# A change to a kernel

A Trainium2 kernel in raw Bass. Each change is traced through the code before it is run; then its result is given, and at the end why.

## The inputs

From the reference program:

~~~python
D_MODEL = 1024
BATCH = 1
SEQ = 256
DEPTH = 2
GRID_W = 64
CTX_LEN = 256
N_MIXERS = 2
N_HEADS = 16
N_KV_HEADS = 4
HEAD_DIM = D_MODEL // N_HEADS
GROUP = N_HEADS // N_KV_HEADS
Q_DIM = N_HEADS * HEAD_DIM
KV_DIM = N_KV_HEADS * HEAD_DIM
WINDOW = 128
BLOCK = 128
ROPE_THETA = 10000.0
ROPE_QUARTER = HEAD_DIM // 4
CONV_WIDTH = 3
D_FF = 2816
N_MOD = 9
RMS_EPS = 1e-6
NEG_INF = -1e30
HALF_STEP = 0.5
DEPTH_2 = 1
HEAD_DIM_2 = 64
ROPE_DIM = HEAD_DIM_2 // 4
ROPE_THETA_2 = 500000.0
NORM_EPS = 1e-6
ATTN_SCALE = HEAD_DIM_2 ** -0.5
NSA_HEADS = 8
NSA_GROUPS = 2
NSA_REP = NSA_HEADS // NSA_GROUPS
CMP_LEN = 32
CMP_STRIDE = 16
CMP_HIDDEN = 256
SEL_BLOCK = 64
SEL_TOPN = 8
WINDOW_2 = 512
WIN_QBLOCK = 128
NSA_QCHUNK = 64
MOBA_HEADS = 8
MOBA_BLOCK = 256
MOBA_TOPK = 3
MOBA_QCHUNK = 16
PAD_MULT = 256
D_FF_2 = ((-(-8 * D_MODEL // 3)) + 255) // 256 * 256
PLE_DIM = 256
IN_COLS = sum(IN_SPLITS)
IN_CUTS = tuple(int(c) for c in np.cumsum(IN_SPLITS)[:-1])
def setup_inputs(seed=0):
    out = dict(first_inputs(seed))
    for name, value in second_inputs(seed + 1).items():
        if name != "x":
            out[name + "_2"] = value
    return out
def setup_inputs(seed=0):
    import zlib
    import numpy as np
    out = dict(_drawn_inputs(seed))
    spreads = {}
    factors = {'attn_sink': 8.0,
     'nsa_q_gain_2': 7.18,
     'nsa_kc_gain_2': 8.0,
     'nsa_ks_gain_2': 8.0,
     'nsa_kw_gain_2': 8.0,
     'nsa_pe_k_2': 8.0,
     'nsa_pe_v_2': 3.951,
     'moba_q_gain_2': 7.178,
     'moba_k_gain_2': 8.0,
     'g_ple_2': 3.98}
    for name, (base, spread) in spreads.items():
        noise = np.random.default_rng([zlib.crc32(name.encode()), seed]).standard_normal(out[name].shape)
        drawn = base * np.exp(spread * noise) if base else spread * noise
        out[name] = __import__('jax').numpy.asarray(drawn.astype(out[name].dtype))
    for name, factor in factors.items():
        out[name] = (out[name] * factor).astype(out[name].dtype)
    return out
~~~

## The kernel

This version passes the check below. Parts that the changes do not touch are left out, as marked.

~~~python
from contextlib import ExitStack
import concourse.bass as bass
from concourse import mybir
F32 = mybir.dt.float32
F32R = mybir.dt.float32r
I32 = mybir.dt.int32
ALU = mybir.AluOpType
ACT = mybir.ActivationFunctionType
ENG = mybir.EngineType
P = 128
D = 1024
NC = D // P
S = 256
T2 = 2 * S
D_FF = 2816
FFN_HALVES = (12, 10)
assert sum(FFN_HALVES) * P == D_FF
N_MOD = 9
HD = 64
EPS = 1e-6
CREDIT = 2
UNIT = 2048
NEG = -1e30
TWO_PI_HI = 6.28125
TWO_PI_MID = 0.0019350051879882812
TWO_PI_LO = 3.019916050561733e-07
PI_SAFE = 3.1415925
class Count:
    def __init__(self, nc, name):
        self.sem = nc.alloc_semaphore(name)
        self.n = 0
    def inc(self, ins, by=1):
        ins.then_inc(self.sem, by)
        self.n += by
        return self.n
def wait(eng, count, value=None):
    value = count.n if value is None else value
    if not isinstance(value, int) or value > 0:
        eng.wait_ge(count.sem, value)
def build(nc, t, out, vec_at):
    pe, dve, act, sp, pool = nc.tensor, nc.vector, nc.scalar, nc.sync, nc.gpsimd
    mem = ExitStack()
    def sb(name, shape, dt=F32, stack=None):
        return (stack or mem).enter_context(nc.sbuf_tensor(name, list(shape), dt))
# ... lines 45 to 47 left out
    swap2 = sb("swap2", [P, P])
    ident, ones, head_ones, swap1 = (mats[:, j, :] for j in range(4))
# ... lines 50 to 53 left out
    gate_tmp = sb("gate_tmp", [P, 2, T2])
    prod = sb("prod", [P, 2, T2])
    sq = sb("sq", [P, 2, T2])
# ... lines 57 to 61 left out
    ps_g = mem.enter_context(nc.psum_tensor("ps_g", [P, 4, 512], F32))
    ps_s = mem.enter_context(nc.psum_tensor("ps_s", [P, 4, 512], F32))
    def vec(name, j=0, n=1):
        a = vec_at[name] + j
        return vecs[:, a:a + n]
    loaded = [Count(nc, f"loaded{j}") for j in range(2)]
    split_hi = Count(nc, "split_hi")
    split_lo = Count(nc, "split_lo")
    unit_done = Count(nc, "unit_done")
    evac = Count(nc, "evac")
# ... lines 72 to 74 left out
    consts_in = Count(nc, "consts_in")
    v_ = Count(nc, "vector_steps")
    a_ = Count(nc, "scalar_steps")
    p_ = Count(nc, "tensor_steps")
    g_ = Count(nc, "pool_steps")
    mod_loaded = [Count(nc, f"mod_loaded{j}") for j in range(2)]
    mod_done = Count(nc, "mod_done")
    mod_kept = Count(nc, "mod_kept")
# ... lines 83 to 86 left out
    def V(ins):
        return v_.inc(ins)
    def A(ins):
        return a_.inc(ins)
    def PEs(ins):
        return p_.inc(ins)
# ... lines 93 to 106 left out
    class Phase:
        def __init__(self, w, n_units, elems, pe_unit, empty, finish=None, pool=None, mods=False):
# ... lines 109 to 135 left out
        def split(self, ul, slot):
            u = self.u0 + ul
            half = self.elems // 2
            wait(act, loaded[slot], (u - slot) * 8 + 16)
            wait(act, unit_done, u - 1)
            for n in range(2):
                cols = slice(n * half, (n + 1) * half)
                act.activation(w_hi[slot][:, cols], w_raw[slot][:, cols], ACT.Copy).then_inc(split_hi.sem, 1)
            for n in range(2):
                cols = slice(n * half, (n + 1) * half)
                wait(dve, split_hi, 2 * u + n + 1)
                dve.tensor_tensor(w_lo[slot][:, cols], w_raw[slot][:, cols], w_hi[slot][:, cols].bitcast(F32),
                                  ALU.subtract).then_inc(split_lo.sem, 1)
        def multiply(self):
            g0 = N_FIRST + mod_kept.n
            def body(i, ready=None):
                for j in range(self.slots):
                    u = self.u0 + 2 * i + j
                    wait(pe, split_lo, 2 * u + 2)
                    wait(pe, evac, CREDIT + u - 1)
                    self.pe_unit(2 * i + j, j, ready if j == 0 else None).then_inc(unit_done.sem, 1)
                    if self.mods:
                        mod_sum(g0 + 2 * i + j, 1 - j)
            body(0, self.ready)
# ... lines 160 to 169 stand in the diff
                if self.finish is not None:
# ... lines 171 to 177 stand in the diff
                        slot_work(2 * i + j, j, self, 2 * i + 2 + j)
            split_hi.n = split_lo.n = 2 * (self.u0 + self.n)
# ... lines 180 to 186 stand in the diff
                        for j in range(2):
                            self.pool(2 * i + j, j)
                else:
                    for j in range(self.slots):
                        self.pool(j, j)
                sq_made.n += self.n
                sq_added.n += self.n
            evac.n = CREDIT + self.u0 + self.n
# ... lines 195 to 200 stand in the diff
    N_FIRST = 2 * NC + 1
# ... lines 202 to 207 stand in the diff
    mod_sb = sb("mod_sb", [P, N_MODS, 2])
    cond = sb("cond", [P, NC, 2])
    b_mod = vecs[:, vec_at["b_mod"]:vec_at["b_mod"] + 2 * N_MODS].rearrange("p (m s) -> p m s", s=2)
    def mod_load(g, slot):
        if isinstance(g, int) and g == N_FIRST + 1:
            wait(sp, v_, first_mods)
        wait(sp, mod_step, STEPS * (g - N_FIRST - 1))
        sp.dma_start(mod_raw[slot][:], t["w_mod"][g]).then_inc(mod_loaded[slot].sem, 16)
# ... lines 216 to 230 left out
    def mod_products(g, slot):
        wait(dve, mod_loaded[slot], (g - N_FIRST - 1 - slot) * 8 + 16)
        wait(dve, mod_done, SUMMED + g - N_FIRST - 1)
        accumulate(slot, mod_raw[slot][:], mod_step, STEPS * (g - N_FIRST))
    def mod_sum(g, slot):
        wait(pe, mod_step, STEPS * (g - N_FIRST + 1))
        wait(pe, mod_kept, g - N_FIRST - 1)
        partition_sum(2 + slot, 0, slot).then_inc(mod_done.sem, 1)
    def mod_keep(g, slot):
        wait(dve, mod_done, SUMMED + g - N_FIRST + 1)
        dve.tensor_tensor(mod_sb[:, g, :], ps_s[:, 2 + slot, 0:2], b_mod[:, g, :], ALU.add).then_inc(mod_kept.sem, 1)
# ... lines 242 to 251 left out
        ready = []
# ... lines 253 to 273 left out
    ring = [gate_tmp[:, 0, :], gate_tmp[:, 1, :], prod[:, 0, :], prod[:, 1, :]]
# ... lines 275 to 302 left out
    def norm_in(h_hi, h_lo, streams, scale, shift=None):
        T = S * streams
        r = rstd_from_sums(T)
        wait(dve, out_lo)
        wait(dve, evac)
        wait(dve, v_)
        wait(dve, a_)
        parts = [slice(S * s, S * s + S) for s in range(streams)]
        multiplied, high, low = [], [], []
        def multiply(c):
            if c >= 4:
                wait(dve, v_, low[c - 4])
            if shift is not None:
                ins = dve.tensor_tensor(ring[c % 4][:, 0:T], x[:, c, 0:T], r, ALU.mult)
            else:
                ins = dve.scalar_tensor_tensor(ring[c % 4][:, 0:T], x[:, c, 0:T], scale(c, 0), r, ALU.mult, ALU.mult)
            multiplied.append(V(ins))
        def to_high(c):
            buf = ring[c % 4]
            wait(act, v_, multiplied[c])
            if shift is not None:
                for s, cols in enumerate(parts):
                    A(act.activation(buf[:, cols], buf[:, cols], ACT.Identity, bias=shift(c, s), scale=scale(c, s)))
                wait(act, a_)
            high.append(A(act.activation(h_hi[:, c, 0:T], buf[:, 0:T], ACT.Copy)))
        def to_low(c):
            wait(dve, a_, high[c])
            low.append(V(dve.tensor_tensor(h_lo[:, c, 0:T], ring[c % 4][:, 0:T], h_hi[:, c, 0:T].bitcast(F32),
                                           ALU.subtract)))
        multiply(0)
        for c in range(NC + 1):
            if c + 1 < NC:
                multiply(c + 1)
            if c < NC:
                to_high(c)
            if c > 0:
                to_low(c - 1)
        return lambda k: wait(pe, v_, low[k])
    def norm_out(streams, scale):
        T = S * streams
# ... lines 343 to 352 left out
        def multiply(c):
            buf = ring[c % 4][:, 0:T]
# ... lines 355 to 363 stand in the diff
        for c in range(NC):
            if c + 1 < NC:
# ... lines 366 to 372 left out
    PARTS = ((0, 0), (0, 1), (1, 0))
    def features(acts, kc, mt, T, k0=0):
        def unit(ul, slot, ready=None):
# ... lines 376 to 387 left out
        def unit(ul, slot, ready=None):
# ... lines 389 to 399 left out
        def empty(ul, u, slot):
            wait(act, unit_done, u + 1)
            wait(act, evac, CREDIT + u - 1)
            act.activation(gate_tmp[:, slot, 0:T], ps_g[:, 2 * slot, 0:T], func).then_inc(gate_made.sem, 1)
            wait(dve, gate_made, made + ul + 1)
            wait(dve, out_lo, lo + ul - 1)
            dve.tensor_tensor(prod[:, slot, 0:T], gate_tmp[:, slot, 0:T], ps_g[:, 2 * slot + 1, 0:T],
                              ALU.mult).then_inc(evac.sem, 1)
# ... lines 408 to 415 left out
        def empty(ul, u, slot):
            wait(act, unit_done, u + 1)
            act.activation(dst[:, bass.ds(ul * mt, mt), 0:T], ps_g[:, 2 * slot:2 * slot + mt, 0:T],
                           func).then_inc(evac.sem, 1)
        return empty
    def add_to(dst, T, mt=1):
        def empty(ul, u, slot):
            wait(dve, unit_done, u + 1)
            d = dst[:, bass.ds(ul * mt, mt), 0:T]
            dve.tensor_tensor(d, d, ps_g[:, 2 * slot:2 * slot + mt, 0:T], ALU.add).then_inc(evac.sem, 1)
# ... lines 426 to 454 left out
    def ffn_first(w_gu, acts, hid, streams, mods=False):
        return Phase(t[w_gu], FFN_HALVES[0], UNIT, features(acts, NC, 2, S * streams),
                     *gated_split(hid, S * streams, ACT.Silu), mods=mods)
    def ffn(gu0, w_gu, w_down, acts, hid, streams, following, mods=False, into=None):
        T = S * streams
        n0, n1 = FFN_HALVES
# ... lines 461 to 472 left out
        dn0.ready = hidden(n0)
# ... lines 474 to 476 left out
        dn1 = Phase(t[w_down + "b"], NC, n1 * P, features(hid, n1, 1, T), add_to(dst, T, 1),
                    *sum_squares(dst, T, 1), mods=mods)
# ... lines 479 to 485 stand in the diff
    h = [sb(f"h{j}", [P, NC, T2], F32R, b1) for j in range(2)]
# ... lines 487 to 493 stand in the diff
    with ExitStack() as early:
        by_four = [y[:].rearrange("p a (b n) -> p (a b) n", n=P).rearrange("p (m k) n -> p m k n", m=4)]
        by_four += [sb(f"w_mod{j}", [P, 4, NC, P], F32, early)[:] for j in range(3)]
        first_mods = mod_first(by_four)
    hid = [sb(f"hid{j}", [P, FFN_HALVES[0], T2], F32R, b1) for j in range(2)]
    def mod_at(layer, k):
        a = (layer * N_MOD + k) * NC
        return mod_sb[:, a:a + NC, :]
# ... lines 502 to 504 left out
    def adaln(layer, k, n, weight, streams):
        def before():
# ... lines 507 to 514 stand in the diff
                                       ALU.mult, ALU.mult))
            norm_out(streams, lambda c, s: ab[:, 1, c, s:s + 1])
        return before, after
    first = ffn_first("gu00", h, hid, 2, True)
# ... lines 519 to 524 left out
    before, after = adaln(0, 0, 0, 0.5, 2)
    first.ready = before()
# ... lines 527 to 552 left out
    def conv_layer(c1, following):
        before, after = adaln(0, 3, 2, 1.0, 2)
        c1.ready = before()
# ... lines 556 to 575 left out
        c3 = Phase(t["conv_out"], NC // 2, UNIT, features(hid, NC, 2, T2), keep(y, T2), *sum_squares(y, T2, 2),
                   mods=True)
        c2.run(c3)
        out_hi.n += NC // 2
        out_lo.n += NC // 2
# ... lines 581 to 587 stand in the diff
    after()
    first = conv_layer(first, lambda: ffn_first("gu01", h, hid, 2, True))
    before, after = adaln(0, 6, 4, 0.5, 2)
    first.ready = before()
    first = ffn(first, "gu01", "dn01", h, hid, 2, lambda: ffn_first("gu10", h, hid, 2, True), True)
    after()
    before, after = adaln(1, 0, 0, 0.5, 2)
    first.ready = before()
# ... lines 596 to 599 left out
    def kv_first():
        units = features(h, NC, 2, T2), tokens(h, 4)
        dst = k_raw, v_tok.rearrange("p (a b) n -> p a (b n)", a=2)
        def kv_keep(ul, u, slot):
            wait(act, unit_done, u + 1)
            act.activation(dst[slot], ps_g[:, 2 * slot:2 * slot + 2, :], ACT.Copy).then_inc(evac.sem, 1)
# ... lines 606 to 616 stand in the diff
    sem_e = Count(nc, "item_exp")
    sem_r = Count(nc, "item_normed")
    sem_t = Count(nc, "item_turned")
    sem_c = Count(nc, "item_copied")
    sem_o = Count(nc, "item_out")
# ... lines 622 to 627 stand in the diff
        for i, it in enumerate(items):
            if it["close"]:
                tiles_done[i] = len(order)
# ... lines 631 to 646 stand in the diff
                sem_m.inc(dve.tensor_scalar(stats[:, 1, i:i + 1], stats[:, 0, i:i + 1], -0.125, None, ALU.mult))
            else:
                sem_m.inc(dve.tensor_scalar(stats[:, 1, i:i + 1], stats[:, 0, i:i + 1], -0.125,
                                            it["neg_sink"], ALU.mult, ALU.min))
        def s_exp(i):
# ... lines 652 to 658 stand in the diff
                ins = act.activation(stats[:, 3, i:i + 1], it["sink"], ACT.Exp, bias=stats[:, 1, i:i + 1])
            sem_e.inc(ins)
        def s_norm(i):
            it = items[i]
            n = it["n"]
            wait(dve, sem_e, b_e + i + 1)
            if it["sink"] is not None:
                V(dve.tensor_tensor(stats[:, 2, i:i + 1], stats[:, 2, i:i + 1], stats[:, 3, i:i + 1], ALU.add))
# ... lines 667 to 673 stand in the diff
                sem_r.inc(dve.tensor_scalar(p, p, stats[:, 4, i:i + 1], it["weight"], ALU.mult, ALU.mult))
# ... lines 675 to 687 stand in the diff
            it = items[i]
            n = it["n"]
            w = min(P, n)
            m = -(-n // P) * P
# ... lines 692 to 698 stand in the diff
            w = min(P, n)
            wait(pe, sem_c, b_c + i + 1)
# ... lines 701 to 710 left out
        def s_keep(i):
# ... lines 712 to 717 left out
            wait(dve, a_)
            sem_k.inc(dve.tensor_tensor(o_dst[1][:, tile, 0:S], ps_s[:, n % 2, 0:S],
# ... lines 720 to 722 left out
        for e in (a_, evac):
# ... lines 724 to 732 stand in the diff
    def attn_layer(kv, following):
        before, after = adaln(1, 3, 2, 1.0, 2)
        kv.ready = before()
        yf = y[:].rearrange("p a b -> p (a b)")
        q = yf[:, 0:8 * S].rearrange("p (a n) -> p a n", a=8)
        k = yf[:, 8 * S:12 * S].rearrange("p (a n) -> p a n", a=2)
# ... lines 739 to 744 stand in the diff
        wo = Phase(t["attn_o"], NC // 2, UNIT, features(hid, NC, 2, S), keep(y, S), *sum_squares(y, S, 2))
        qp.run(wo)
        wait(pe, evac)
        wait(dve, evac)
        wait(dve, consts_in)
# ... lines 750 to 780 left out
        first = following()
# ... lines 782 to 784 left out
    first = attn_layer(first, lambda: ffn_first("gu11", h, hid, 1))
    before, after = adaln(1, 6, 4, 0.5, 1)
    first.ready = before()
    first = ffn(first, "gu11", "dn11", h, hid, 1, lambda: Phase(t["w_in_a"], 8, UNIT, None, None))
    after()
    for e in (v_, a_, evac):
        wait(act, e)
# ... lines 792 to 798 stand in the diff
    flat = sb("flat", [P, 2, 16, 2, 15], F32, b2)
    rope2 = sb("rope2", [P, 2, S], F32, b2)
# ... lines 801 to 806 stand in the diff
    branch = small[:, 0:48].rearrange("p (q n) -> p q n", q=2)
    hid_c = small[:, 48:168].rearrange("p (k m n) -> p k m n", k=2, m=2)
# ... lines 809 to 814 stand in the diff
        (mod_raw[1][:].rearrange("p a b -> p (a b)"), t["cw1"][1][:, 1024:2048]),
# ... lines 816 to 821 stand in the diff
    ]
    for dst, src in loads2:
        consts_in.inc(act.dma_start(dst, src), 16)
    def compress_w(kv, jp, m):
        cols = slice(m * P, (m + 1) * P)
        if kv == 1:
            return yt[:, jp, cols]
        if jp < 8:
            return x[:, jp, S + m * P:S + (m + 1) * P]
        return mod_raw[(jp - 8) // 4][:, 2 * (jp % 4) + m, :]
    def norm2(name):
        return norm_in(h[0], h[1], 1, lambda c, s: vec(name, c))
    feat = features(h, NC, 2, S)
    tok2 = tokens(h, 2)
    def tok_keep(col):
        def go(ul, u, slot):
            wait(act, unit_done, u + 1)
            c = col(ul)
            act.activation(v_tok[:, :, c:c + S], ps_g[:, 2 * slot, :].rearrange("p (a n) -> p a n", a=2),
                           ACT.Copy).then_inc(evac.sem, 1)
# ... lines 842 to 844 left out
    ph_a.pe_unit, ph_a.empty, ph_a.ready = feat, qk_keep, norm2("g_mix")
    vs_keep = tok_keep(lambda ul: 0)
    def b_keep(ul, u, slot):
        if slot == 0:
            wait(act, unit_done, u + 1)
            act.activation(qk[:, 16:18, :], ps_g[:, 0:2, 0:S], ACT.Copy).then_inc(evac.sem, 1)
# ... lines 851 to 853 left out
    ph_a.run(ph_b)
# ... lines 855 to 871 stand in the diff
            for src in range(2):
                for k in range(4):
                    for n, (wp, ap) in enumerate(PARTS):
                        mm = pe.matmul(ps_g[:, 2 * slot + m, src * S:(src + 1) * S],
# ... lines 876 to 880 left out
    def merge_keep(ul, u, slot):
# ... lines 882 to 885 left out
        dve.tensor_tensor(pa, gates[:, bass.ds(2 * ul, 2), :], ps_g[:, 2 * slot:2 * slot + 2, 0:S],
                          ALU.mult).then_inc(merge.sem, 1)
        dve.tensor_tensor(pb, gates[:, bass.ds(2 * ul + NC, 2), :], ps_g[:, 2 * slot:2 * slot + 2, S:T2],
                          ALU.mult).then_inc(evac.sem, 1)
        wait(dve, merge, 3 * ul + 2)
        wait(dve, evac, CREDIT + u + 1)
        dve.tensor_tensor(pc, pa, pb, ALU.add).then_inc(merge.sem, 1)
        wait(act, merge, 3 * ul + 3)
        act.activation(h[0][:, bass.ds(2 * ul, 2), :], pc, ACT.Copy).then_inc(out_hi.sem, 1)
        wait(dve, out_hi, hi0 + ul + 1)
        dve.tensor_tensor(h[1][:, bass.ds(2 * ul, 2), :], pc, h[0][:, bass.ds(2 * ul, 2), :].bitcast(F32),
# ... lines 897 to 1008 stand in the diff
        for half in range(2):
            head = half * 4 + tile
            rows = slice(half * HD, (half + 1) * HD)
# ... lines 1012 to 1024 left out
        for half in range(2):
# ... lines 1026 to 1044 left out
    first = ffn_first("gu2", h, hid, 1)
# ... lines 1046 to 1048 left out
    first.ready = norm2("g_ffn")
# ... lines 1050 to 1053 left out
    ph_g.ready = norm2("g_ple")
# ... lines 1055 to 1082 left out
def _units(w, kc, cols):
    import numpy as np
    K, N = w.shape
# ... lines 1086 to 1092 left out
def _paired(a, b):
    import numpy as np
    K = a.shape[0]
    return np.stack([a.reshape(K, -1, P), b.reshape(K, -1, P)], axis=2).reshape(K, -1)
def layout(i):
    import numpy as np
    f32 = np.float32
    t, cols, vec_at = {}, [], {}
# ... lines 1101 to 1111 left out
    two = lambda a: np.tile(a, 2)
# ... lines 1113 to 1122 left out
    add("inv_freq", np.tile(np.concatenate([f2, f2, np.zeros(HD - 16, f32)]), 2))
    add("any_block", (np.arange(P) >= 31).astype(f32))
    t["vecs"] = np.ascontiguousarray(np.concatenate(cols, axis=1))
    eye = np.eye(P, dtype=f32)
    head_ones = np.kron(np.eye(2), np.ones((HD, HD))).astype(f32)
    quarter = HD // 4
    def swap(pairs):
        m = np.zeros((P, P), f32)
        for base in (0, HD):
            for lo, hi in pairs:
                m[base + hi, base + lo] = -1.0
                m[base + lo, base + hi] = 1.0
# ... lines 1135 to 1140 stand in the diff
    ang = np.stack([(tok // 64).astype(f32)[:, None] * inv, (tok % 64).astype(f32)[:, None] * inv], axis=1)
    ang = np.repeat(ang[:, :, None, :], 2, axis=2).reshape(S, HD)
    t["rope1"] = np.ascontiguousarray(np.stack([np.tile(np.cos(ang).T, (2, 1)), np.tile(np.sin(ang).T, (2, 1))], axis=1)).astype(f32)
    band = np.zeros((P, 2, T2), f32)
    for qt in range(2):
# ... lines 1146 to 1151 left out
    n0, n1 = FFN_HALVES
# ... lines 1153 to 1205 left out
~~~

## The check

Each version is built for the chip and then run in the instruction-level simulator with its race detector on. The run must end, and the outputs must be finite and agree with the reference within bounds. A version can fail by a data race, a semaphore race, a deadlock, NaN or inf, wrong values, a read of memory that it has not written, or a refusal by the build. The simulator fills memory that was never written with NaN and refuses most reads of bytes that still belong to an earlier tile. The race detector takes semaphore waits and drains, with what follows from them, as order. Queue order serves between TensorE's matmuls and transposes, except in the row-tile case below; on another engine it does not order a compute instruction's write after an earlier compute instruction's read, whatever the distance. It also counts as data races, when nothing orders them, two engines on one PSUM bank and 32-partition quadrant, reads included; two matmuls from different row tiles of one tiling mode into one bank and quadrant; and two Pool instructions in which different Q7 cores both read or both write the same 16 partitions, the cores being counted from each operand's start partition. A wait on an engine's compute instruction covers its earlier compute instructions. Most reads of SBUF or PSUM bytes last written under another tensor's name are refused, padding included.

## Change 1, to the kernel above

~~~diff
--- before.py
+++ after.py
@@ -160,10 +160,10 @@
             if self.nb > 1:
                 with nc.Fori(1, self.nb, engines=(ENG.PE,)) as i:
                     body(i)
-        def run(self, after=None):
+        def run(self, after=None, put_off=False):
             self.multiply()
             g0 = N_FIRST + mod_kept.n
-            def slot_work(ul, j, following, ul_following):
+            def slot_work(ul, j, following, ul_following, last=False):
                 self.empty(ul, self.u0 + ul, j)
                 if following is not None:
                     following.split(ul_following, j)
@@ -171,7 +171,10 @@
                     self.finish(ul, self.u0 + ul, j)
                 if self.mods:
                     mod_keep(g0 + ul, 1 - j)
-                    mod_products(g0 + ul + 1, j)
+                    if last and put_off:
+                        deferred.append((g0 + ul + 1, j))
+                    else:
+                        mod_products(g0 + ul + 1, j)
             if self.nb > 1:
                 with nc.Fori(0, self.nb - 1, engines=(ENG.DVE, ENG.Activation)) as i:
                     for j in range(2):
@@ -180,7 +183,7 @@
             unit_done.n = self.u0 + self.n
             for j in range(self.slots):
                 ul = 2 * self.nb - 2 + j
-                slot_work(ul, j, after if after is not None and j < after.n else None, j)
+                slot_work(ul, j, after if after is not None and j < after.n else None, j, j == 1)
             if self.pool is not None:
                 if self.nb > 1:
                     with nc.Fori(0, self.nb, engines=(ENG.Pool,)) as i:
@@ -195,6 +198,21 @@
             if self.mods:
                 mod_done.n += self.n
                 mod_kept.n += self.n
+        def run_beside(self, sides, after):
+            for ul in range(self.n):
+                u, j = self.u0 + ul, ul % 2
+                wait(pe, split_lo, 2 * u + 2)
+                wait(pe, evac, CREDIT + u - 1)
+                self.pe_unit(ul, j, None).then_inc(unit_done.sem, 1)
+                self.empty(ul, u, j)
+                if ul + 2 < self.n:
+                    self.split(ul + 2, j)
+                else:
+                    after.split(ul + 2 - self.n, j)
+                sides[ul]()
+            split_hi.n = split_lo.n = 2 * (self.u0 + self.n)
+            unit_done.n = self.u0 + self.n
+            evac.n = CREDIT + self.u0 + self.n
         def first_splits(self):
             for j in range(self.slots):
                 self.split(j, j)
@@ -202,6 +220,7 @@
     N_MODS = 2 * N_MOD * NC
     STEPS = 2 * NC
     SUMMED = NC
+    deferred = []
     mods_sent = [N_FIRST]
     mods_ahead = [N_FIRST]
     mod_raw = [sb(f"mod_raw{j}", [P, NC, P]) for j in range(2)]
@@ -355,9 +374,9 @@
             wait(dve, a_, scaled[c])
             multiplied.append(V(dve.tensor_tensor(buf, buf, r, ALU.mult)))
         def ahead():
+            wait(act, v_)
             to_scaled(0)
             to_scaled(1)
-        wait(act, v_)
         r = rstd_from_sums(T, ahead)
         wait(act, p_)
         multiply(0)
@@ -479,7 +498,7 @@
         gu1.run(dn1)
         dn1.ready = hidden(n1)
         first = following()
-        dn1.run(first)
+        dn1.run(first, put_off=True)
         return first
     ab = sb("ab", [P, 2, NC, 2])
     b1 = ExitStack()
@@ -487,7 +506,7 @@
     wide = sb("wide", [P, NC, 2, S + 2], F32, b1)
     band = mod_raw[0][:].rearrange("p a b -> p (a b)").rearrange("p (q n) -> p q n", q=2)
     rope1 = mod_raw[1][:, 0:4, :].rearrange("p a b -> p (a b)").rearrange("p (q n) -> p q n", q=2)
-    score_slots = [gate_tmp[:, 0, :], gate_tmp[:, 1, :], sq[:, 0, :]]
+    score_slots = [gate_tmp[:, 0, :], gate_tmp[:, 1, :], sq[:, 0, :], sq[:, 1, :]]
     wait(pe, a_, A(act.activation(cond[:], vec("cond", 0, 2 * NC).rearrange("p (k s) -> p k s", s=2), ACT.Silu)))
     wait(dve, a_)
     wait(act, v_)
@@ -507,8 +526,11 @@
             wait(dve, mod_kept)
             V(dve.scalar_tensor_tensor(ab[:, 0], mod_at(layer, k + 1), 1.0, g_at(layer, n), ALU.add, ALU.mult))
             wait(act, v_)
-            return norm_in(h[0], h[1], streams, lambda c, s: ab[:, 0, c, s:s + 1],
-                           lambda c, s: mod_at(layer, k)[:, c, s:s + 1])
+            ready = norm_in(h[0], h[1], streams, lambda c, s: ab[:, 0, c, s:s + 1],
+                            lambda c, s: mod_at(layer, k)[:, c, s:s + 1])
+            while deferred:
+                mod_products(*deferred.pop())
+            return ready
         def after(streams=streams):
             wait(dve, mod_kept)
             V(dve.scalar_tensor_tensor(ab[:, 1], mod_at(layer, k + 2), weight, g_at(layer, n + 1),
@@ -581,7 +603,7 @@
         wait(act, out_lo)
         c3.ready = lambda k: wait(pe, out_lo, base + k // 2 + 1)
         first = following()
-        c3.run(first)
+        c3.run(first, put_off=True)
         after()
         return first
     first = ffn(first, "gu00", "dn00", h, hid, 2, conv_first, True)
@@ -606,11 +628,6 @@
         mod_load(N_MODS - 1, 1)
         return Phase(t["attn_kv"], 2, UNIT, lambda ul, slot, ready: units[slot](ul, slot, ready), kv_keep)
     first = ffn(first, "gu10", "dn10", h, hid, 2, kv_first, True)
-    assert mod_kept.n + N_FIRST == N_MODS - 1
-    mod_sum(N_MODS - 1, 1)
-    mod_keep(N_MODS - 1, 1)
-    mod_done.n += 1
-    mod_kept.n += 1
     after()
     sem_s = Count(nc, "item_scores")
     sem_m = Count(nc, "item_max")
@@ -622,6 +639,7 @@
     sem_k = Count(nc, "tile_kept")
     def attention(items, o_dst, scratch, probs):
         N = len(items)
+        turned = [ps_g[:, 3, :], ps_s[:, 2, :], ps_s[:, 3, :]]
         b_s, b_m, b_e, b_r, b_t, b_c, b_o, b_k = (c.n for c in (sem_s, sem_m, sem_e, sem_r, sem_t, sem_c, sem_o, sem_k))
         tiles_done = {}
         order = []
@@ -631,16 +649,16 @@
                 order.append(it["tile"])
         def s_scores(i):
             it = items[i]
-            if i >= 2:
-                wait(pe, sem_m, b_m + i - 1)
-            sem_s.inc(pe.matmul(ps_g[:, i % 2, 0:it["n"]], it["q"], it["k"], start=True, stop=True))
+            if i >= 3:
+                wait(pe, sem_m, b_m + i - 2)
+            sem_s.inc(pe.matmul(ps_g[:, i % 3, 0:it["n"]], it["q"], it["k"], start=True, stop=True))
         def s_max(i):
             it = items[i]
             n = it["n"]
             wait(dve, sem_s, b_s + i + 1)
-            if i >= 3:
-                wait(dve, sem_t, b_t + i - 2)
-            V(dve.tensor_tensor_reduce(scratch[i % 3][:, 0:n], ps_g[:, i % 2, 0:n], it["mask"], 1.0, -3.0e38,
+            if i >= 4:
+                wait(dve, sem_t, b_t + i - 3)
+            V(dve.tensor_tensor_reduce(scratch[i % 4][:, 0:n], ps_g[:, i % 3, 0:n], it["mask"], 1.0, -3.0e38,
                                        ALU.add, ALU.max, stats[:, 0, i:i + 1]))
             wait(dve, v_)
             if it["sink"] is None:
@@ -652,7 +670,7 @@
             it = items[i]
             n = it["n"]
             wait(act, sem_m, b_m + i + 1)
-            ins = act.activation(scratch[i % 3][:, 0:n], scratch[i % 3][:, 0:n], ACT.Exp,
+            ins = act.activation(scratch[i % 4][:, 0:n], scratch[i % 4][:, 0:n], ACT.Exp,
                                  bias=stats[:, 1, i:i + 1], scale=0.125, accum_out=stats[:, 2, i:i + 1])
             if it["sink"] is not None:
                 A(ins)
@@ -667,7 +685,7 @@
                 wait(dve, v_)
             V(dve.reciprocal(stats[:, 4, i:i + 1], stats[:, 2, i:i + 1]))
             wait(dve, v_)
-            p = scratch[i % 3][:, 0:n]
+            p = scratch[i % 4][:, 0:n]
             if it["weight"] is None:
                 sem_r.inc(dve.tensor_scalar(p, p, stats[:, 4, i:i + 1], None, ALU.mult))
             else:
@@ -675,13 +693,13 @@
         def s_turn(i):
             it = items[i]
             wait(pe, sem_r, b_r + i + 1)
-            if i >= 2:
-                wait(pe, sem_c, b_c + i - 1)
+            if i >= 3:
+                wait(pe, sem_c, b_c + i - 2)
             k = 0
             while k * P < it["n"]:
                 w = min(P, it["n"] - k * P)
-                ins = pe.transpose(ps_g[0:w, 2 + i % 2, k * P:(k + 1) * P],
-                                   scratch[i % 3][:, k * P:k * P + w], ident)
+                ins = pe.transpose(turned[i % 3][0:w, k * P:(k + 1) * P],
+                                   scratch[i % 4][:, k * P:k * P + w], ident)
                 k += 1
             sem_t.inc(ins)
         def s_copy(i):
@@ -692,7 +710,7 @@
             wait(act, sem_t, b_t + i + 1)
             if i >= 2:
                 wait(act, sem_o, b_o + i - 1)
-            sem_c.inc(act.activation(probs[0:w, i % 2, 0:m], ps_g[0:w, 2 + i % 2, 0:m], ACT.Copy))
+            sem_c.inc(act.activation(probs[0:w, i % 2, 0:m], turned[i % 3][0:w, 0:m], ACT.Copy))
         def s_out(i):
             it = items[i]
             n = it["n"]
@@ -724,9 +742,9 @@
             wait(dve, e)
         for e in (v_, p_):
             wait(act, e)
-        for s in range(N + 6):
-            for stage, lag in ((s_scores, 0), (s_max, 0), (s_exp, 0), (s_norm, 1), (s_turn, 2), (s_copy, 2),
-                               (s_out, 3), (s_keep, 4)):
+        for s in range(N + 7):
+            for stage, lag in ((s_scores, 0), (s_max, 0), (s_exp, 0), (s_norm, 1), (s_turn, 3), (s_copy, 3),
+                               (s_out, 4), (s_keep, 5)):
                 if 0 <= s - lag < N:
                     stage(s - lag)
         wait(pe, sem_k)
@@ -739,6 +757,11 @@
         m1 = yf[:, 12 * S:14 * S].rearrange("p (a n) -> p a n", a=2)
         qp = Phase(t["attn_q"], NC // 2, UNIT, features(h, NC, 2, S), keep(q_raw, S))
         kv.run(qp)
+        assert mod_kept.n + N_FIRST == N_MODS - 1
+        mod_sum(N_MODS - 1, 1)
+        mod_keep(N_MODS - 1, 1)
+        mod_done.n += 1
+        mod_kept.n += 1
         wait(act, mod_done)
         for dst, src in ((band, t["band"]), (rope1, t["rope1"])):
             consts_in.inc(act.dma_start(dst, src), 16)
@@ -792,7 +815,6 @@
     b1.close()
     b2 = ExitStack()
     h = [sb(f"b2_h{j}", [P, NC, S], F32R, b2) for j in range(2)]
-    hid = [sb(f"b2_hid{j}", [P, FFN_HALVES[0], S], F32R, b2) for j in range(2)]
     qk = sb("qk", [P, 18, S], F32, b2)
     gates = sb("gates", [P, 2 * NC, S], F32, b2)
     v_tok = sb("v_tok", [P, 2, 3 * S], F32, b2)
@@ -801,6 +823,7 @@
     causal = sb("causal", [P, S + 30], F32, b2)
     gn = [sb(f"gn{j}", [P, NC * 24], F32R, b2) for j in range(2)]
     small = sb("small", [P, 320], F32, b2)
+    small_i = sb("small_i", [P, S], I32, b2)
     gate_n = sb("gate_n", [P, NC * 24], F32, b2)
     pos_i = sb("pos_i", [P, S], I32, b2)
     p_in = sb("p_in", [P, 2, S], F32, b2)
@@ -809,6 +832,11 @@
     kc = small[:, 168:183]
     kc_tmp = small[:, 184:199]
     yt = y[:].rearrange("p a b -> p (a b)").rearrange("p (a n) -> p a n", n=S)
+    NT = 14
+    early = ExitStack()
+    to_row = sb("to_row", [P, NT, 2 * NT], F32, early)
+    from_row = sb("from_row", [2 * NT, NT, P], F32, early)
+    rows = sb("rows", [2 * NT, S], F32, early)
     loads2 = [
         (x[:, :, S:T2], t["cw1"][0].rearrange("p (k n) -> p k n", k=8)),
         (mod_raw[0][:].rearrange("p a b -> p (a b)"), t["cw1"][1][:, 0:1024]),
@@ -816,6 +844,8 @@
         (y[:, 0:4, :].rearrange("p a b -> p (a b)"), t["cw1"][2]),
         (y[:, 4:8, :].rearrange("p a b -> p (a b)"), t["cw1"][3]),
         (causal[:], t["causal"]),
+        (to_row[:], t["to_row"]),
+        (from_row[:], t["from_row"]),
         (gate_n[:], t["gate_n"]),
         (p_in[:], t["p"]),
         (pos_i[:], t["positions"].partition_broadcast(P)),
@@ -855,17 +885,201 @@
     ph_c = Phase(t["w_in_c"], 2, UNIT, tok2, tok_keep(lambda ul: S + ul * S))
     ph_b.run(ph_c)
     ph_d = Phase(t["w_in_d"], 8, UNIT, feat, keep(gates, S, 2, ACT.Sigmoid))
-    ph_c.run(ph_d)
     wait(act, consts_in)
-    wait(dve, a_, A(act.activation(gn[0][:], gate_n[:], ACT.Copy)))
-    wait(pe, v_, V(dve.tensor_tensor(gn[1][:], gate_n[:], gn[0][:].bitcast(F32), ALU.subtract)))
-    for qt in range(2):
-        for k in range(NC):
-            for n, (wp, ap) in enumerate(PARTS):
-                mm = pe.matmul(ps_s[:, 2 + qt, 0:24], h[ap][:, k, qt * P:(qt + 1) * P],
-                               gn[wp][:, k * 24:(k + 1) * 24], start=(k == 0 and n == 0),
-                               stop=(k == NC - 1 and n == 2))
-    PEs(mm)
+    wait(dve, consts_in)
+    wait(dve, evac)
+    def branch_matmuls():
+        wait(pe, v_)
+        for qt in range(2):
+            for k in range(NC):
+                for n, (wp, ap) in enumerate(PARTS):
+                    mm = pe.matmul(ps_s[:, 2 + qt, 0:24], h[ap][:, k, qt * P:(qt + 1) * P],
+                                   gn[wp][:, k * 24:(k + 1) * 24], start=(k == 0 and n == 0),
+                                   stop=(k == NC - 1 and n == 2))
+        PEs(mm)
+    def branch_gates():
+        wait(act, p_)
+        wait(dve, a_, A(act.activation(branch, ps_s[:, 2:4, 0:24], ACT.Sigmoid)))
+        comp = branch.rearrange("p q (h b) -> p q h b", b=3)
+        V(dve.tensor_scalar(comp[:, 0, :, 0], comp[:, 0, :, 0], vec("any_block"), None, ALU.mult))
+    pos_f, turns, kf, ang = (sq[:, 0, 0:S], sq[:, 0, S:T2], sq[:, 1, 0:S], sq[:, 1, S:T2])
+    k_int = small_i[:]
+    def step(ins):
+        V(ins)
+        wait(dve, v_)
+    def angles(n, quarter_turn, shift):
+        rope = rope2[:, n, :]
+        step(dve.tensor_scalar(turns, ang, 0.15915494309189535, quarter_turn, ALU.mult, ALU.add))
+        step(dve.tensor_copy(k_int, turns))
+        step(dve.tensor_copy(kf, k_int))
+        step(dve.scalar_tensor_tensor(rope, kf, -TWO_PI_HI, ang, ALU.mult, ALU.add))
+        step(dve.scalar_tensor_tensor(rope, kf, -TWO_PI_MID, rope, ALU.mult, ALU.add))
+        step(dve.scalar_tensor_tensor(rope, kf, -TWO_PI_LO, rope, ALU.mult, ALU.add))
+        step(dve.tensor_scalar(rope, rope, shift, PI_SAFE, ALU.add, ALU.min))
+        step(dve.tensor_scalar(rope, rope, -PI_SAFE, None, ALU.max))
+    def flatten(kv):
+        pe_col = vec("pe_k" if kv == 0 else "pe_v", 0, 16)
+        for g in range(2):
+            for odd in range(2):
+                half = slice(odd * HD, (odd + 1) * HD)
+                by16 = qk[half, 14 + 2 * kv + g, :].rearrange("p (c j) -> p j c", j=16)
+                for late in range(2):
+                    V(dve.tensor_tensor(flat[half, kv, 8 * late:8 * late + 8, g, :],
+                                        by16[:, odd:16:2, late:late + 15],
+                                        pe_col[half, 8 * late:8 * late + 8].unsqueeze(2).to_broadcast([HD, 8, 15]),
+                                        ALU.add))
+    def compress(kv, m):
+        for jp in range(16):
+            mm = pe.matmul(ps_s[:, 1, kv * 64 + m * 32:kv * 64 + m * 32 + 30], compress_w(kv, jp, m),
+                           flat[:, kv, jp, :, :].rearrange("p g c -> p (g c)"), start=(jp == 0), stop=(jp == 15))
+        return PEs(mm)
+    v_cmp = flat[0:15, 1, 0:5, :, :].rearrange("p a b c -> p (a b c)")[:, 0:2 * HD]
+    KC = slice(128, 143)
+    def compress_second():
+        wait(pe, a_)
+        for g in range(2):
+            for m in range(2):
+                mm = pe.matmul(ps_s[g * HD:(g + 1) * HD, 1, KC], vec("cw2_k", m * HD, HD),
+                               hid_c[:, 0, m, g * 15:g * 15 + 15], start=(m == 0), stop=(m == 1))
+        for g in range(2):
+            for m in range(2):
+                mm = pe.matmul(ps_s[0:15, 1, S + g * HD:S + (g + 1) * HD], hid_c[:, 1, m, g * 15:g * 15 + 15],
+                               vec("cw2_v", m * HD, HD), start=(m == 0), stop=(m == 1))
+        PEs(mm)
+    def square(pair):
+        A(act.activation(ring[pair % 4].rearrange("p (a n) -> p a n", a=2), qk[:, 2 * pair:2 * pair + 2, :],
+                         ACT.Square))
+    def sum_rows(pairs):
+        wait(pe, a_)
+        for j in [2 * pair + n for pair in pairs for n in range(2)]:
+            mm = pe.matmul(ps_s[0:2 * NT, 0, 0:S], to_row[:, j, :], ring[j // 2 % 4][:, S * (j % 2):S * (j % 2) + S],
+                           start=(j == 0), stop=(j == NT - 1))
+        PEs(mm)
+    def rstd_rows():
+        wait(dve, p_)
+        wait(act, v_, V(dve.tensor_scalar(rows[:], ps_s[0:2 * NT, 0, 0:S], 1.0 / HD, EPS, ALU.mult, ALU.add)))
+        wait(dve, a_, A(act.activation(rows[:], rows[:], ACT.Sqrt)))
+        V(dve.reciprocal(rows[:], rows[:]))
+    BANKS = (2, 3, 0)
+    def spread(pairs):
+        wait(pe, v_)
+        for n, pair in enumerate(pairs):
+            for j in (2 * pair, 2 * pair + 1):
+                mm = pe.matmul(ps_s[:, BANKS[n], S * (j % 2):S * (j % 2) + S], from_row[:, j, :], rows[:],
+                               start=True, stop=True)
+            PEs(mm)
+    def normalise(pairs):
+        wait(dve, p_)
+        for n, pair in enumerate(pairs):
+            for j in (2 * pair, 2 * pair + 1):
+                V(dve.scalar_tensor_tensor(qk[:, j, :], qk[:, j, :], vec("qk_gain", j),
+                                           ps_s[:, BANKS[n], S * (j % 2):S * (j % 2) + S], ALU.mult, ALU.mult))
+    cos2, sin2 = rope2[:, 0:1, :], rope2[:, 1:2, :]
+    def swap(pairs, n0=0):
+        wait(pe, v_)
+        for n, pair in enumerate(pairs):
+            PEs(pe.matmul(ps_s[:, BANKS[n0 + n], :], swap2[:], qk[:, 2 * pair:2 * pair + 2, :], start=True, stop=True))
+    def rotate(pairs, n0=0):
+        wait(pool, p_)
+        wait(pool, v_)
+        wait(pool, a_)
+        wait(dve, p_)
+        sines = []
+        for n, pair in enumerate(pairs):
+            two = qk[:, 2 * pair:2 * pair + 2, :]
+            g_.inc(pool.tensor_tensor(two, two, cos2.to_broadcast([P, 2, S]), ALU.mult))
+            m1 = ring[pair % 4].rearrange("p (a n) -> p a n", a=2)
+            V(dve.tensor_tensor(m1, ps_s[:, BANKS[n0 + n], :].rearrange("p (a n) -> p a n", a=2),
+                                sin2.to_broadcast([P, 2, S]), ALU.mult))
+            sines.append((two, m1))
+        wait(dve, v_)
+        g0 = g_.n - len(pairs)
+        for n, (two, m1) in enumerate(sines):
+            wait(dve, g_, g0 + n + 1)
+            V(dve.tensor_tensor(two, two, m1, ALU.add))
+    def kc_first():
+        wait(act, p_)
+        A(act.activation(kc, ps_s[:, 1, KC], ACT.Copy))
+        A(act.activation(v_cmp, ps_s[0:15, 1, S:S + 2 * HD], ACT.Copy))
+        wait(act, a_)
+        A(act.activation(kc_tmp, kc, ACT.Square))
+    def kc_sum():
+        wait(pe, a_)
+        PEs(pe.matmul(ps_s[:, 1, KC], head_ones, kc_tmp, start=True, stop=True))
+    def kc_norm():
+        wait(dve, p_)
+        wait(act, v_, V(dve.tensor_scalar(kc_tmp, ps_s[:, 1, KC], 1.0 / HD, EPS, ALU.mult, ALU.add)))
+        wait(dve, a_, A(act.activation(kc_tmp, kc_tmp, ACT.Sqrt)))
+        step(dve.reciprocal(kc_tmp, kc_tmp))
+        V(dve.scalar_tensor_tensor(kc, kc, vec("kc_gain"), kc_tmp, ALU.mult, ALU.mult))
+    def kc_swap():
+        wait(pe, v_)
+        PEs(pe.matmul(ps_s[:, 1, KC], swap2[:], kc, start=True, stop=True))
+    def kc_rotate():
+        ends = slice(31, S, 16)
+        wait(dve, p_)
+        V(dve.tensor_tensor(kc_tmp, ps_s[:, 1, KC], rope2[:, 1, ends], ALU.mult))
+        step(dve.tensor_tensor(kc, kc, rope2[:, 0, ends], ALU.mult))
+        V(dve.tensor_tensor(kc, kc, kc_tmp, ALU.add))
+    def silu_hidden(kv):
+        wait(act, p_)
+        A(act.activation(hid_c[:, kv, :, :],
+                         ps_s[:, 1, kv * 64:kv * 64 + 64].rearrange("p (m n) -> p m n", m=2)[:, :, 0:30], ACT.Silu))
+    def side_c0():
+        wait(dve, a_, A(act.activation(gn[0][:], gate_n[:], ACT.Copy)))
+        V(dve.tensor_tensor(gn[1][:], gate_n[:], gn[0][:].bitcast(F32), ALU.subtract))
+        flatten(0)
+        step(dve.tensor_copy(pos_f, pos_i[:]))
+        step(dve.tensor_scalar(ang, pos_f, vec("inv_freq"), None, ALU.mult))
+    def side_c1():
+        branch_matmuls()
+        angles(0, 0.25, 1.5707963267948966)
+        for pair in range(4):
+            square(pair)
+    def side_d0():
+        sum_rows(range(4))
+        angles(1, 0.0, 0.0)
+        flatten(1)
+        wait(act, p_)
+        for pair in range(4, 7):
+            square(pair)
+        branch_gates()
+    def side_d1():
+        sum_rows(range(4, 7))
+        rstd_rows()
+        compress(0, 0)
+    def side_d2():
+        compress(0, 1)
+        spread((0, 1, 2))
+        normalise((0, 1, 2))
+        silu_hidden(0)
+    def side_d3():
+        spread((3, 4, 5))
+        normalise((3, 4, 5))
+        compress(1, 0)
+        wait(act, v_)
+        A(act.activation(rope2[:], rope2[:], ACT.Sin))
+    def side_d4():
+        spread((6,))
+        normalise((6,))
+        compress(1, 1)
+        silu_hidden(1)
+    def side_d5():
+        swap((0, 1, 2))
+        rotate((0, 1, 2))
+        compress_second()
+        kc_first()
+    def side_d6():
+        swap((3, 4, 5))
+        rotate((3, 4, 5))
+        kc_sum()
+        kc_norm()
+    def side_d7():
+        swap((6,))
+        kc_swap()
+        rotate((6,))
+        kc_rotate()
+    ph_c.run_beside([side_c0, side_c1], ph_d)
     def up_unit(ul, slot, ready):
         w = [w_[slot][:].rearrange("p (k n) -> p k n", k=NC) for w_ in (w_hi, w_lo)]
         for m in range(2):
@@ -897,112 +1111,12 @@
                           ALU.subtract).then_inc(merge.sem, 1)
     hi0 = out_hi.n
     ph_up = Phase(t["w_up"], 4, UNIT, up_unit, merge_keep)
-    ph_d.run(ph_up)
-    wait(act, p_)
-    wait(dve, a_, A(act.activation(branch, ps_s[:, 2:4, 0:24], ACT.Sigmoid)))
-    comp = branch.rearrange("p q (h b) -> p q h b", b=3)
-    V(dve.tensor_scalar(comp[:, 0, :, 0], comp[:, 0, :, 0], vec("any_block"), None, ALU.mult))
-    wait(dve, consts_in)
-    wait(dve, evac)
-    pos_f, turns, kf, ang = (sq[:, 0, 0:S], sq[:, 0, S:T2], sq[:, 1, 0:S], sq[:, 1, S:T2])
-    k_int = prod[:, 1, S:T2].bitcast(I32)
-    def step(ins):
-        V(ins)
-        wait(dve, v_)
-    step(dve.tensor_copy(pos_f, pos_i[:]))
-    step(dve.tensor_scalar(ang, pos_f, vec("inv_freq"), None, ALU.mult))
-    for n, (quarter_turn, shift) in enumerate(((0.25, 1.5707963267948966), (0.0, 0.0))):
-        r = rope2[:, n, :]
-        step(dve.tensor_scalar(turns, ang, 0.15915494309189535, quarter_turn, ALU.mult, ALU.add))
-        step(dve.tensor_copy(k_int, turns))
-        step(dve.tensor_copy(kf, k_int))
-        step(dve.scalar_tensor_tensor(r, kf, -TWO_PI_HI, ang, ALU.mult, ALU.add))
-        step(dve.scalar_tensor_tensor(r, kf, -TWO_PI_MID, r, ALU.mult, ALU.add))
-        step(dve.scalar_tensor_tensor(r, kf, -TWO_PI_LO, r, ALU.mult, ALU.add))
-        step(dve.tensor_scalar(r, r, shift, PI_SAFE, ALU.add, ALU.min))
-        step(dve.tensor_scalar(r, r, -PI_SAFE, None, ALU.max))
-    wait(act, v_)
-    A(act.activation(rope2[:], rope2[:], ACT.Sin))
-    for kv in range(2):
-        pe_col = vec("pe_k" if kv == 0 else "pe_v", 0, 16)
-        for g in range(2):
-            for odd in range(2):
-                rows = slice(odd * HD, (odd + 1) * HD)
-                by16 = qk[rows, 14 + 2 * kv + g, :].rearrange("p (c j) -> p j c", j=16)
-                for late in range(2):
-                    V(dve.tensor_tensor(flat[rows, kv, 8 * late:8 * late + 8, g, :],
-                                        by16[:, odd:16:2, late:late + 15],
-                                        pe_col[rows, 8 * late:8 * late + 8].unsqueeze(2).to_broadcast([HD, 8, 15]),
-                                        ALU.add))
-    wait(pe, v_)
-    wait(pe, consts_in)
-    for kv in range(2):
-        for m in range(2):
-            for jp in range(16):
-                mm = pe.matmul(ps_s[:, kv, m * 32:m * 32 + 30], compress_w(kv, jp, m),
-                               flat[:, kv, jp, :, :].rearrange("p g c -> p (g c)"),
-                               start=(jp == 0), stop=(jp == 15))
-        PEs(mm)
-        wait(act, p_)
-        A(act.activation(hid_c[:, kv, :, :], ps_s[:, kv, 0:64].rearrange("p (m n) -> p m n", m=2)[:, :, 0:30], ACT.Silu))
-    wait(pe, a_)
-    for g in range(2):
-        for m in range(2):
-            mm = pe.matmul(ps_s[g * HD:(g + 1) * HD, 2, 0:15], vec("cw2_k", m * HD, HD),
-                           hid_c[:, 0, m, g * 15:g * 15 + 15], start=(m == 0), stop=(m == 1))
-    PEs(mm)
-    for g in range(2):
-        for m in range(2):
-            mm = pe.matmul(ps_s[0:15, 3, g * HD:(g + 1) * HD], hid_c[:, 1, m, g * 15:g * 15 + 15],
-                           vec("cw2_v", m * HD, HD), start=(m == 0), stop=(m == 1))
-    PEs(mm)
-    v_cmp = flat[0:15, 1, 0:5, :, :].rearrange("p a b c -> p (a b c)")[:, 0:2 * HD]
-    wait(act, p_)
-    wait(dve, a_, A(act.activation(kc, ps_s[:, 2, 0:15], ACT.Copy)))
-    A(act.activation(v_cmp, ps_s[0:15, 3, 0:2 * HD], ACT.Copy))
-    NT = 14
-    for e in (p_, v_, a_, evac):
-        wait(act, e)
-    A(act.activation(yt[:, 0:NT, :], qk[:, 0:NT, :], ACT.Square))
-    A(act.activation(kc_tmp, kc, ACT.Square))
-    wait(pe, a_)
-    banks = [ps_g[:, j, :] for j in range(4)] + [ps_s[:, j, :] for j in range(4)]
-    for j in range(NT // 2):
-        PEs(pe.matmul(banks[j], head_ones, yt[:, 2 * j:2 * j + 2, :], start=True, stop=True))
-    PEs(pe.matmul(banks[7][:, 0:15], head_ones, kc_tmp, start=True, stop=True))
-    wait(dve, p_)
-    for j in range(NT // 2):
-        V(dve.tensor_scalar(yt[:, 2 * j:2 * j + 2, :].rearrange("p a n -> p (a n)"), banks[j], 1.0 / HD, EPS,
-                            ALU.mult, ALU.add))
-    V(dve.tensor_scalar(kc_tmp, banks[7][:, 0:15], 1.0 / HD, EPS, ALU.mult, ALU.add))
-    wait(act, v_)
-    A(act.activation(yt[:, 0:NT, :], yt[:, 0:NT, :], ACT.Sqrt))
-    A(act.activation(kc_tmp, kc_tmp, ACT.Sqrt))
-    wait(dve, a_)
-    V(dve.reciprocal(yt[:, 0:NT, :], yt[:, 0:NT, :]))
-    V(dve.reciprocal(kc_tmp, kc_tmp))
-    wait(dve, v_)
-    for j in range(NT):
-        V(dve.scalar_tensor_tensor(qk[:, j, :], qk[:, j, :], vec("qk_gain", j), yt[:, j, :], ALU.mult, ALU.mult))
-    V(dve.scalar_tensor_tensor(kc, kc, vec("kc_gain"), kc_tmp, ALU.mult, ALU.mult))
-    wait(pe, v_)
-    for j in range(NT // 2):
-        PEs(pe.matmul(banks[j], swap2[:], qk[:, 2 * j:2 * j + 2, :], start=True, stop=True))
-    PEs(pe.matmul(banks[7][:, 0:15], swap2[:], kc, start=True, stop=True))
-    wait(dve, p_)
-    wait(dve, v_)
-    cos2, sin2 = rope2[:, 0:1, :], rope2[:, 1:2, :]
-    for j in range(NT // 2):
-        V(dve.tensor_tensor(yt[:, 2 * j:2 * j + 2, :], banks[j].rearrange("p (a n) -> p a n", a=2),
-                            sin2.to_broadcast([P, 2, S]), ALU.mult))
-    V(dve.tensor_tensor(qk[:, 0:NT, :], qk[:, 0:NT, :], cos2.to_broadcast([P, NT, S]), ALU.mult))
-    ends = slice(31, S, 16)
-    V(dve.tensor_tensor(kc_tmp, banks[7][:, 0:15], rope2[:, 1, ends], ALU.mult))
-    V(dve.tensor_tensor(kc, kc, rope2[:, 0, ends], ALU.mult))
-    wait(dve, v_)
-    V(dve.tensor_tensor(qk[:, 0:NT, :], qk[:, 0:NT, :], yt[:, 0:NT, :], ALU.add))
-    V(dve.tensor_tensor(kc, kc, kc_tmp, ALU.add))
-    wait(dve, v_)
+    wait(pool, evac)
+    ph_d.run_beside([side_d0, side_d1, side_d2, side_d3, side_d4, side_d5, side_d6, side_d7], ph_up)
+    for e in (pe, dve, act):
+        wait(e, v_)
+    early.close()
+    hid = [sb(f"b2_hid{j}", [P, FFN_HALVES[0], S], F32R, b2) for j in range(2)]
     items = []
     no_sink = dict(sink=None, neg_sink=None)
     for tile in range(4):
@@ -1135,6 +1249,9 @@
         return m
     swap1 = swap([(b + j, b + quarter + j) for b in (0, 2 * quarter) for j in range(quarter)])
     t["mats"] = np.ascontiguousarray(np.stack([eye, np.ones((P, P), f32), head_ones, swap1], axis=1))
+    to_row = np.kron(np.eye(14), np.repeat(np.eye(2), HD, axis=0)).astype(f32)
+    t["to_row"] = np.ascontiguousarray(to_row.reshape(14, P, 28).transpose(1, 0, 2))
+    t["from_row"] = np.ascontiguousarray(to_row.reshape(14, P, 28).transpose(2, 0, 1))
     t["swap2"] = swap([(j, 8 + j) for j in range(8)])
     tok = np.arange(S)
     inv = (np.float32(10000.0) ** (-np.arange(quarter, dtype=f32) / np.float32(quarter))).astype(f32)
~~~

### Trace

1. Hunks, in the diff's order.
 - `run`/`slot_work`: gain `put_off`/`last`, which push the last `mod_products` onto `deferred`.
 - `run_beside`: unrolled phase with a side call after each unit; touches `split_hi`, `split_lo`, `unit_done`, `evac`.
 - `norm_out`: `wait(act, v_)` moves into `ahead`.
 - `dn1.run` and `c3.run` take `put_off=True`; `before` drains `deferred`.
 - `score_slots`: a fourth slot, `sq[:, 1, :]`.
 - Last modulation sum: moves from after the ffn to after `kv.run(qp)`.
 - `attention`: three score banks (`ps_g` 0..2), three turned banks (`ps_g` 3, `ps_s` 2, 3), four scratch slots, lags grown by one.
 - Second layer: `hid` allocated late; `small_i`, `to_row`, `from_row`, `rows` new; two more loads.
 - Block after `ph_b`: becomes side functions using `ps_s` banks 0..3, `ring`, `rope2`, `small`, `flat`; Pool gains a multiply.
 - `layout`: two new arrays.

2. Deferred products. With `put_off`, slot j=1 of the last pair appends `(g0 + ul + 1, 1)`. `after()` follows and then `before()` pops it before the next phase's `run`, whose `mod_sum` waits `mod_step`. In the last ffn `mods` is False, so nothing is appended. For `kv_first` the entry is `N_MODS - 1`; `before` of `adaln(1, 3, ...)` pops it and `mod_sum(N_MODS - 1, 1)` comes after `kv.run(qp)`. `wait(act, mod_done)` still precedes the loads into `band` and `rope1`. This is in order.

3. `norm_out`. Does ACT scale before `ab` is written? `ahead` begins with `wait(act, v_)` before `to_scaled(0)`. Where `rstd_from_sums` calls it is left out, but the wait precedes the scaling. Closed.

4. Attention. Trip i=3: `s_scores(3)` writes `ps_g` bank 0 after `wait(pe, sem_m, b_m + 2)`, which is item 1. The reader of bank 0 is item 0's max, covered by item 1's on DVE (item 0's own count is b_m + 1). `s_turn(3)` writes `turned[0]` after `sem_c` b_c + 1, the copy of item 0. `s_max(4)` writes scratch 0 after `sem_t` b_t + 1, item 0. `s_out` lands in `ps_s` banks 0 and 1, apart from turned banks 2 and 3. Lags: `s_turn` at step 3 needs `sem_r` of item 0, issued at step 1. No cycle, and N+7 steps exceed the largest lag of 5.

5. `run_beside` counts. At unit u PE waits `split_lo` 2u+2 and `evac` CREDIT+u-1. After unit u `evac` is CREDIT+u+1, so the wait covers units up to u-2. The split for unit ul was issued in trip ul-2. So at trip ul the unit waits give PE sight of ACT only up to trip ul-2. The last two trips split `after` 0 and 1. No deadlock appears.

6. The side banks. Bank 0: `sum_rows` in d0 (j 0..7) and d1 (j 8..13) forms one group, start at j=0 only; `rstd_rows` waits `p_`. Banks 2 and 3: `branch_matmuls` in c1, read by ACT in d0; DVE waits `a_` and then issues a V for `comp`, and `spread` in d2 waits `v_`. Ordered. Each `spread` waits `v_`, covering the previous `normalise`.

7. Bank 1. Writers: `compress(0, 0)` in d1, `compress(0, 1)` in d2. Reader: `silu_hidden(0)` at the end of d2, `ps_s[:, 1, 0:64]` on ACT, after `wait(act, p_)`. Next writer: `compress(1, 0)` in d3, `ps_s[:, 1, 64:94]` on PE. Question: what holds PE until the ACT read is done? `compress` contains no wait. d3 begins with `spread((3, 4, 5))`, which does `wait(pe, v_)`.

8. Following that `v_`. Its latest V is the last `normalise((0, 1, 2))` of d2; `split` increments `split_lo`, not `v_`. Before it on DVE, trip 2's `split(4)` waited `split_hi`, made by ACT before `silu_hidden(0)` in ACT's order. So this V knows nothing of the silu.

9. The other route is the waits in front of unit 3. `split_lo` for unit 3 comes from `split(3)` in trip 1. `evac` CREDIT+u-1 is met by unit 1's `keep`, also trip 1. Both precede trip 2's silu. `ready` is None; the body of the `features` unit is left out, and its printed call passes no wait. The first DVE action that sees ACT past the silu is `split(5)` in trip 3, but no V after it has been issued when d3's `spread` takes its `v_` value. The `normalise` of d3 comes after that on DVE and PE does not wait for it before `compress(1, 0)`.

10. So `silu_hidden(0)` reads bank 1 on all partitions while PE's `compress(1, 0)` may write bank 1, columns 64 on. The columns differ, yet the Trainium skill's PSUM page says a collision is per bank × 32-partition quadrant, not per address, reads included. The check counts it as a data race. The removed block used `ps_s[:, kv, ...]`, separate banks for kv 0 and 1, so it had no such pair.

11. Remaining spots. `compress(1, 1)` in d4: `spread((6,))` waits `v_` of d3, after `split(5)`, which covers the silu. `compress_second` and `kc_sum` do `wait(pe, a_)`; `kc_swap` waits `v_`. `rotate` on DVE reads `rope2` after `Sin`: trip 4's `split(6)` waited on an ACT instruction after `Sin`. Pool waits `a_` itself, and touches only SBUF. Loads of `to_row`: ACT and DVE wait `consts_in`, and PE inherits it through `v_`. `k_int` is in its own I32 tensor. `rows` at 28 partitions is written before `spread` reads it.

12. Weighing. The only open pair is ACT's read in d2 against PE's write in d3 on `ps_s` bank 1. It is absent from every printed semaphore chain, so a detector that goes by ordering should report it however the timing falls. A hidden wait inside the left-out unit could close it but is not shown. Nothing else found fails sooner. The forecast is a data race on a PSUM bank.

Verdict before the run: it fails with a data race (chance of passing: 12 in 100).

### Result

The version failed with a data race.

~~~text
PsumBankConflict: PSUM bank conflict (core 0): PE WRITE(ps_s) and the earlier Activation READ(ps_s) both use PSUM bank 5, partitions 0-31, and nothing orders them: the earlier instruction is Activation instruction #1119 and engine PE is only synchronized with Activation instructions through #1118.
Prior Instruction I-15851 : ACT Activation wait:S[tensor_steps]>=39 out=[dt.float32@small_set+48:[[320, 128], [1, 60]]] in=[dt.float32@ps_s_set+512:[[2048, 128], [32, 2], [1, 30]], 0, 1, 0] func=ActivationFunctionType.Silu  update:S[scalar_steps]++1
Current Instruction I-15926 :  PE Matmult out=[dt.float32@ps_s_set+576:[[2048, 128], [1, 30]]] in=[dt.float32@flat_set+480:[[960, 128], [1, 30]], dt.float32@y_set:[[4096, 128], [1, 128]]] start_tensor_calc=True stop_tensor_calc=False tile_size=(128, 128) tile_position=(0, 0) 
~~~

## Trying a fix

Steps 7 to 10 found this fault. The ACT Silu is `silu_hidden(0)` at `ps_s_set+512`; the PE write at `+576` is `compress(1, 0)`. PE is synchronized only through #1118, one short of #1119. It needs an ACT wait immediately before that write.

~~~diff
--- before.py
+++ after.py
@@ -1057,4 +1057,5 @@
         spread((3, 4, 5))
         normalise((3, 4, 5))
+        wait(pe, a_)
         compress(1, 0)
         wait(act, v_)
~~~

At this point `a_` counts `silu_hidden(0)` but not the later `Sin`, so PE waits for exactly the read that was open. That Silu waits only for tensor steps already issued, so no cycle arises. No increment or storage is added. `compress(1, 1)` inherits the order, and the later bank 1 writers have their own waits. The remaining risk is a second fault in the long rewritten block or in left-out lines. Chance of passing: 77 in 100.

The patched version passed the check.

The pass confirms that ordering the later compress matmul after the Silu closes the conflict, and that no second fault stood behind it in this check; the patched version was not run on a chip. The patch cures the fault with no more order than the pair needs. It gives up only the overlap of `compress(1, 0)`, and of PE's work after it, with ACT's work up to that Silu. A wait at the start of `compress` would also serve.

## Why change 1 failed

The rule is the one the trace took from the Trainium skill's PSUM page: a bank and quadrant collide even at disjoint columns, reads included. Before the change the two kv results lay in different banks, so the Silu of one and the matmuls of the other needed no order between them. A chip would be harmed if the two overlapped in time: that page measures collision errors and wrong reads (this kernel: not run).

The trace in hindsight. The forecast before the first run was right. Steps 7 to 10 decided it, and named the exact pair that the message prints. Step 4 is false in "after `wait(pe, sem_m, b_m + 2)`, which is item 1": the code is `b_m + i - 2`, so i=3 waits for b_m + 1, item 0's own count. The bank is still safe, because item 0 is its reader.

Step 9 rested on the left-out `features` unit body, and step 12 kept it as a doubt; the result settles that no wait there ordered PE past the Silu. The trace named no second fault, and the patched version showed none.

To carry over. When work that had separate PSUM banks is packed into columns of one bank, trace for each new matmul which semaphore shows PE that the other engine's last read or write of that bank and quadrant is done, and recount what a shared count covered when it was taken.
